# A change to a kernel

A Trainium2 kernel in raw Bass. Each change is traced through the code before it is run; then its result is given, and at the end why.

## The inputs

From the reference program:

~~~python
D_MODEL = 1024
BATCH = 1
SEQ = 256
DEPTH = 2
MLA_HEADS = 8
MLA_NOPE = 64
MLA_ROPE = 32
MLA_QK = MLA_NOPE + MLA_ROPE
MLA_V = 64
MLA_Q_RANK = 384
MLA_KV_RANK = 256
ROPE_BASE = 10000.0
Q_BLOCK = 128
GLA_HEADS = 4
GLA_DK = 64
GLA_DV = 128
GLA_GATE_RANK = 16
GLA_TAU = 16.0
GLA_CHUNK = 64
S5_CH = 512
S5_GROUP = 16
S5_GROUPS = S5_CH // S5_GROUP
S5_STATE = 64
S5_DT_MIN = 0.001
S5_DT_MAX = 0.1
N_BRANCH = 3
BRANCH_W = 512
D_FF = 4 * D_MODEL
EPS = 1e-6
IN_SIZES = (MLA_Q_RANK, MLA_KV_RANK, MLA_ROPE,
            GLA_HEADS * GLA_DK, GLA_HEADS * GLA_DK, GLA_HEADS * GLA_DV, GLA_GATE_RANK, GLA_HEADS * GLA_DV,
            S5_CH,
            N_BRANCH * D_MODEL)
D_IN = sum(IN_SIZES)
DEPTH_2 = 1
HEAD_DIM = 64
HEADS_PER_GROUP = 8
DILATED_GROUPS = ((128, 1), (512, 4), (2048, 16))
N_GROUPS = len(DILATED_GROUPS)
N_ATTN_HEADS = N_GROUPS * HEADS_PER_GROUP
ATTN_W = N_ATTN_HEADS * HEAD_DIM
ATTN_OUT_W = HEADS_PER_GROUP * HEAD_DIM
BLOCK = 128
RMS_EPS = 1e-6
def setup_inputs(seed=0):
    out = dict(first_inputs(seed))
    for name, value in second_inputs(seed + 1).items():
        if name != "x":
            out[name + "_2"] = value
    return out
def setup_inputs(seed=0):
    import zlib
    import numpy as np
    out = dict(_drawn_inputs(seed))
    spreads = {}
    factors = {'mla_q_norm_g': 8.0,
     'mla_kv_norm_g': 8.0,
     'mla_q_head_g': 8.0,
     'mla_k_head_g': 8.0,
     'gla_b_gate': 2.752,
     'gla_out_g': 5.876,
     's5_lam_re': 64.0,
     's5_b_re': 3.423,
     's5_b_im': 3.375,
     's5_c_re': 3.444,
     's5_c_im': 3.448,
     's5_b_glu': 48.772,
     'gate_b': 8.0,
     'rel_bias_table_2': 8.005,
     'b_glu_2': 18.075,
     'b_dw_2': 9.731,
     'b_conv_ln_2': 18.719,
     'b_conv_out_2': 12.407,
     'g_post_ffn_2': 8.524,
     'g_pre_mix_2': 6.216,
     'g_conv_ln_2': 6.663,
     'g_post_mix_2': 7.252}
    for name, (base, spread) in spreads.items():
        noise = np.random.default_rng([zlib.crc32(name.encode()), seed]).standard_normal(out[name].shape)
        drawn = base * np.exp(spread * noise) if base else spread * noise
        out[name] = __import__('jax').numpy.asarray(drawn.astype(out[name].dtype))
    for name, factor in factors.items():
        out[name] = (out[name] * factor).astype(out[name].dtype)
    return out
~~~

## The kernel

This version passes the check below. Parts that the changes do not touch are left out, as marked.

~~~python
import numpy as np
P = 128
T = 256
NT = T // P
DM = 1024
KD = DM // P
DEPTH = 2
HEADS, NOPE, ROPE, VD = 8, 64, 32, 64
QK = NOPE + ROPE
QR, KVR = 384, 256
GH, GDK, GDV, GRANK, CHUNK = 4, 64, 128, 16, 64
S5C, S5G, S5I, S5N = 512, 32, 16, 64
# ... lines 13 to 32 left out
ROWS = {}
def _rows():
    at = 0
# ... lines 36 to 43 left out
def shape_constants():
    f = np.float32
    parts, where, at = [], {}, 0
# ... lines 47 to 89 left out
def first_slabs():
    s = [("w_in", 0, KD, c, n) for c, n in Z_COLS]
    s += [("w_in", 4 * P * (i % 2), 4, C_GV + 256 * (i // 2), 256) for i in range(4)]
    gates = [("w_in", 0, KD, C_GATE + P * gate_tile(i), P) for i in range(24)]
# ... lines 94 to 103 left out
    up = [[("w_ff1", 0, KD, P * (2 * c + i), P) for i in range(2)] for c in range(FF // 256)]
    down = [[("w_ff2", P * (2 * c + i), 1, 0, DM) for i in range(2)] for c in range(FF // 256)]
    s += up[0]
# ... lines 107 to 117 stand in the diff
    import concourse.bass as bass
    from concourse import mybir
    from concourse.alu_op_type import AluOpType as ALU
    ACT = mybir.ActivationFunctionType
    AX = mybir.AxisListType
# ... lines 123 to 136 stand in the diff
    NU = U_FF + NCH
    PG_BANKS = 3
    ctx = ExitStack()
    with ctx:
# ... lines 141 to 144 left out
        def sig(name, per, base=0):
            return Signal(sem(name), per, base)
        xt = sb("xt", [P, NT, DM])
        hN = sb("hN", [P, KD, T])
        h_hi = sb("h_hi", [P, KD, T], f32r)
        h_lo = sb("h_lo", [P, KD, T], f32r)
# ... lines 151 to 160 left out
        rows = sb("rows", [P, P])
        cols = sb("cols", [P, P])
        def C(name, p0=0, p1=P):
            at, n = where[name]
            return cst[p0:p1, at:at + n]
# ... lines 166 to 211 left out
        ps = ctx.enter_context(nc.psum_tensor("ps", [P, 8 * 512], f32))
        def bank(i):
            return ps[:, 512 * i:512 * i + 512]
        def pair(i):
            return bank(i).rearrange("p (a t) -> p a t", a=2)
        PG = [bank(i) for i in range(PG_BANKS)]
        PY = bank(3)
        PA = [bank(4 + i) for i in range(4)]
        PAall = ps[:, 2048:4096]
        NP = KD // 2
# ... lines 222 to 229 left out
        def ps_h(j):
            return PAall[:, T * j:T * j + T]
# ... lines 232 to 234 left out
        used = sig("used", NS, 1)
# ... lines 236 to 248 left out
        ht_ps = sig("ht_ps", 2 * NP)
        tm_out = sig("tm_out", 6)
        hf_ok = sig("hf_ok", 2 * NP)
        hh_ok = sig("hh_ok", NP)
        hl_ok = sig("hl_ok", NP)
# ... lines 254 to 303 left out
        x_mid = sig("x_mid", NP)
        ff_sq = sig("ff_sq", NCH)
        rows_zero = sig("rows_zero", 0)
        x_end = sig("x_end", NP, NP)
# ... lines 308 to 312 left out
        def col(name, i=0, p0=0, p1=P):
            at = ROWS[name][0] + i
            return cols[p0:p1, at:at + 1]
        def slab_w(i, part):
            w, r0, kt, c0, n = SLABS[i]
# ... lines 318 to 324 stand in the diff
        NC2 = FFN2 // 256
        second = ExitStack()
        q2 = sb("q2", [P, 12, T], c=second)
        k2 = sb("k2", [P, 12, T], c=second)
        v2 = sb("v2", [P, NT, ATTN_W], c=second)
        BB = sb("BB", [P, 24, 2 * P], c=second)
        Up = sb("Up", [P, KD, CONVW - 1 + T], c=second)
        CA = sb("CA", [P, KD, T], c=second)
# ... lines 333 to 336 left out
        wc = sb("wc", [P, KD, CONVW], c=second)
        nb2 = sb("nb2", [P, 16], c=second)
        st2 = sb("st2", [P, 64], c=second)
        second.close()
# ... lines 341 to 351 stand in the diff
        brow_out = sig("brow_out", 0)
        bb_in = sig("bb_in", 0)
        cols2_ps = sig("cols2_ps", 0)
        cols2_ok = sig("cols2_ok", 0)
# ... lines 356 to 384 left out
        def col2(name, i=0):
            at = ROWS2[name][0] + i
            return cols[:, at:at + 1]
# ... lines 388 to 396 left out
        S_AT, PT_AT = 2048, 3072
        def o2_ps(pr):
            return reverse(PY[:, 0:T].rearrange("p (n c) -> p n c", c=P))
        def norm_rows(act, A_, l, k, b):
# ... lines 401 to 404 left out
            A_(nt[:, c], nt[:, c], ACT.Ln, scale=1.0 / DM, bias=C("eps")).then_inc(norm_ln.s, 1)
            act.wait_ge(norm_ln.s, norm_ln(l, n))
            A_(nt[:, c], nt[:, c], ACT.Exp, scale=-0.5).then_inc(norm_rs.s, 1)
        def norm_diag(dve, V, l, k):
            for b in range(NT):
                c = slice(2 * k + b, 2 * k + b + 1)
                dve.wait_ge(norm_rs.s, norm_rs(l, 2 * k + b + 1))
                V.tensor_scalar(dg[:, b, :], C("ident"), nt[:, c], None, ALU.mult).then_inc(dg_ok.s, 1)
        def norm_h(dve, V, l, gain_col, gain):
            for j in range(KD):
                if j % 2 == 0:
                    dve.wait_ge(ht_ps.s, ht_ps(l, j // 2 + 1))
# ... lines 417 to 426 stand in the diff
                    ins.then_inc(hl_ok.s, 1)
        def x_to_h(pe, MM, l, k):
            for b in range(NT):
                pe.wait_ge(dg_ok.s, dg_ok(l, 2 * k + b + 1))
                for j in range(KD):
                    last = MM(PAall[:, T * j + P * b:T * j + P * b + P], xt[:, b, P * j:P * j + P], dg[:, b, :],
                              start=True, stop=True)
                    if b == 1 and j % 2:
                        last.then_inc(ht_ps.s, 1)
        def down(MM, l, w, f, k, first_k, last_k):
            wh, wl = (x[:, 0, :] for x in w)
            for b in range(NT):
                tb = slice(P * b, P * b + P)
                for x, y, n in ((f_hi[f], wh, 0), (f_hi[f], wl, 1), (f_lo[f], wh, 2)):
                    for h in range(2):
                        last = MM(ps_tok(2 * b + h), x[:, k, tb], y[:, 512 * h:512 * h + 512],
                                  start=first_k and n == 0, stop=last_k and n == 2, skip_group_check=True)
# ... lines 444 to 483 stand in the diff
            sp.wait_ge(stored.s, 16 * NT)
# ... lines 485 to 491 stand in the diff
                nc.gpsimd.tensor_tensor(out=w_lo[i % RING][:, 0:kt * n], in0=raw[i % RING][:, 0:kt * n],
                                        in1=w_hi[i % RING][:, 0:kt * n], op=ALU.subtract).then_inc(lo_done.s, 1)
        def act_second(act):
# ... lines 495 to 497 left out
            def link(ins):
                step[0] += 1
                ins.then_inc(step2_a.s, 1)
                act.wait_ge(step2_a.s, step[0])
            def prep(upto):
# ... lines 503 to 509 stand in the diff
                    act.wait_ge(used.s, used(L, max(i - RING + 1, 0)))
                    A_(w_hi[i % RING][:, 0:kt * n], raw[i % RING][:, 0:kt * n], ACT.Copy).then_inc(hi_done.s, 1)
            def evacuate(u, last, writes):
                prep(last + RING)
                act.wait_ge(used.s, used(L, last + 1))
# ... lines 515 to 518 left out
            def rms(src, n, dst, eps="eps"):
                act.preload_act_table_set("natural_log_exp_and_others")
                link(A_(dst, src, ACT.Ln, scale=1.0 / n, bias=C(eps)))
                return A_(dst, dst, ACT.Exp, scale=-0.5)
            def pre_norm(k):
                for b in range(NT):
                    if k == 1:
                        act.wait_ge(x_end.s, x_end(L, 2 * b + 2 - NP))
# ... lines 527 to 532 stand in the diff
                    if b == 0:
                        act.wait_ge(tm_out.s, tm_out(L, 3 * k - 1))
                    else:
                        act.wait_ge(used.s, used(L, slab + 1))
                    c = slice(4 + b, 5 + b)
                    link(A_(sqt[:, b, :], ps_half(b), ACT.Square, accum_out=nt[:, c]))
# ... lines 539 to 545 stand in the diff
                    act.wait_ge(glu_ok.s, j - 1)
# ... lines 547 to 553 stand in the diff
                    d = dst[:, 2 * u:2 * u + 2, :].rearrange("p a t -> p (a t)").rearrange("p (n c) -> p n c", c=P)
                    evacuate(V0 + u, J0 + 2 * u + 1, [(d, src if r else reverse(src), ACT.Copy, {})])
            for u in range(6):
                evacuate(V_V + u, J_V + 2 * u + 1,
                         [(v2[:, :, 256 * u:256 * u + 256], pair((V_V + u) % 3), ACT.Copy, {})])
# ... lines 559 to 562 left out
            A_(rs[:, T:2 * T], PY[:, 0:T], ACT.Copy, scale=1.0 / DM).then_inc(mu_ok.s, 1)
            act.wait_ge(xc_ok.s, 1)
            A_(sq[:, :, :], CA[:, :, :], ACT.Square).then_inc(lsq_ok.s, 1)
# ... lines 566 to 589 left out
            for n in range(16):
# ... lines 591 to 594 left out
                A_(PT2[n % 2][:, 0:w], ps[:, PT_AT:PT_AT + w], ACT.Copy).then_inc(pt2_ok.s, 1)
                if n + 1 < 16:
                    exps(n + 1)
                if n % 4 == 3:
                    u = n // 4
                    b = pair((V_CO + u) % 3)
                    evacuate(V_CO + u, J_CO + 2 * u + 1, [
                        (hN[:, 2 * u + i, :], b[:, i, :], ACT.Identity,
                         dict(scale=0.5, bias=col2("b_conv_out", 2 * u + i)))
                        for i in range(2)])
            take_pair(3)
            prep(J_FF + 1)
# ... lines 607 to 618 stand in the diff
                u = V_FF + 2 * c
                th, gt, up_ = ffb[c % 2]
                evacuate(u, up2_at(c) + 1, [(gt, pair(u % 3), ACT.Copy, {}),
                                            (th, pair(u % 3), ACT.Tanh, dict(scale=0.5))])
                evacuate(u + 1, up2_at(c) + 3, [(up_, pair((u + 1) % 3), ACT.Copy, {})])
            prep(N2)
            post_norm(2, N2 - 1)
        def dve_second(dve):
            V = nc.vector
            step = [0]
            def link(ins):
                step[0] += 1
                ins.then_inc(step2_d.s, 1)
                dve.wait_ge(step2_d.s, step[0])
            def tt(out, a, b, op):
                return V.tensor_tensor(out=out, in0=a, in1=b, op=op)
            def stt(out, a, s, b, op0, op1):
                return V.scalar_tensor_tensor(out=out, in0=a, scalar=s, in1=b, op0=op0, op1=op1)
            def post_norm(k):
                for i in range(4):
                    b = i // 2
                    if i % 2 == 0:
                        dve.wait_ge(post_rs.s, 2 * (k - 1) + b + 1)
                    stt(tok(sqt, i), ps_tok(i), nt[:, 4 + b:5 + b], gp[:, k - 1, 512 * (i % 2):512 * (i % 2) + 512],
# ... lines 643 to 662 stand in the diff
                stt(Up[:, j, CONVW - 1:], fr[:, j % 2, 1, :], 1.0, fr[:, j % 2, 0, :], ALU.add, ALU.mult)\
                    .then_inc(glu_ok.s, 1)
            HALF = KD // 2
            for j in range(HALF):
                glu(j)
            for first_tile in (0, HALF):
# ... lines 669 to 684 stand in the diff
                .then_inc(xc_ok.s, 1)
            dve.wait_ge(xc_ok.s, 1)
# ... lines 687 to 691 left out
            for p in range(NP):
                stt(piece(CA, p), piece(sq, p), 1.0, piece(CA, p), ALU.add, ALU.mult).then_inc(hf_ok.s, 1)
            def maxima(n):
# ... lines 695 to 701 left out
                stt(dst, S3, 0.125, bias, ALU.mult, ALU.add).then_inc(s2_rd.s, 1)
# ... lines 703 to 705 left out
            def normalise(n):
                w = 3 * P * (n % 2 + 1)
                dve.wait_ge(p2_ex.s, n + 1)
# ... lines 709 to 715 stand in the diff
                if n + 1 < 16:
                    if n >= 1:
# ... lines 718 to 720 left out
            dve.wait_ge(evac.s, evac(L, V_CO + 4))
            stt(gc, gc, 1.0, hN[:, :, :], ALU.add, ALU.mult).then_inc(co_ok.s, 1)
            dve.wait_ge(co_ok.s, 1)
            dve.wait_ge(used.s, used(L, J_AO + 4))
            stt(g, g, 1.0, PAall.rearrange("p (a t) -> p a t", t=T), ALU.add, ALU.mult).then_inc(ao_ok.s, 1)
            dve.wait_ge(ao_ok.s, 1)
            for p in range(NP):
                tt(piece(g, p), piece(g, p), piece(gc, p), ALU.add).then_inc(hf_ok.s, 1)
# ... lines 729 to 735 stand in the diff
                if c >= 2:
                    dve.wait_ge(used.s, used(L, down2_at(c - 2) + 2))
                link(stt(gt, th, 1.0, gt, ALU.add, ALU.mult))
                link(tt(gt, gt, up_, ALU.mult))
                link(V.tensor_scalar(f_hi[c % 2][:, :, :], gt, 0.5, None, ALU.mult))
                stt(f_lo[c % 2][:, :, :], gt, 0.5, f_hi[c % 2][:, :, :], ALU.mult, ALU.subtract).then_inc(ff2_ok.s, 1)
            post_norm(2)
        def pe_second(pe):
            MM = nc.tensor.matmul
            ones = C("ones")
            def split_mm(out, w, x, first_k, last_k, skip=False):
                MM(out, w[0], x[0], start=first_k, stop=False, skip_group_check=skip)
# ... lines 748 to 754 stand in the diff
                return slab2(i, w_hi), slab2(i, w_lo)
            def product32(i, out, c0, x, fresh=None):
                w, _ = weights(i)
                kt = SL2[i][2]
                for k in range(kt):
                    if fresh is not None and k % 2 == 0:
                        pe.wait_ge(hf_ok.s, hf_ok(L, NP * fresh + k // 2 + 1))
                    last = MM(out, w[:, k, c0:c0 + P], x[:, k, :], start=k == 0, stop=k == kt - 1)
                return last
            def free(u):
                pe.wait_ge(evac.s, evac(L, max(u - PG_BANKS + 1, 0)))
            def product(i, out, c0, x_hi, x_lo, fresh=None):
                wh, wl = weights(i)
# ... lines 768 to 774 stand in the diff
            def token_major(out, w, half):
# ... lines 776 to 784 stand in the diff
                    last = MM(out, ones, x[:, j, :], start=j == 0, stop=j == n - 1)
                return last
            def tiles(J0, V0, lo, hi):
                for t in range(lo, hi):
# ... lines 789 to 815 stand in the diff
            def scores(n):
                h, b = n // 2, n % 2
                w = P * (b + 1)
                rr_ = slice(64 * (h % 2), 64 * (h % 2) + 64)
                if n:
                    pe.wait_ge(s2_rd.s, n)
                for g in range(3):
                    t = (8 * g + h) // 2
                    at = S_AT + w * g
# ... lines 825 to 862 left out
            for s in range(4):
                for m in range(2):
                    last = product32(J_AO + s, pair(4 + s)[:, m, :], P * m, o2)
                last.then_inc(used.s, 1)
            pe.wait_ge(ao_ok.s, 1)
# ... lines 868 to 874 stand in the diff
                    if k == KD - 1 and i < 3:
                        last.then_inc(tm_out.s, 1)
                last.then_inc(used.s, 1)
            x_to_h(pe, MM, L, 1)
            def up(c):
                for s in range(2):
                    u = V_FF + 2 * c + s
# ... lines 882 to 888 stand in the diff
                    up(c + 1)
                pe.wait_ge(ff2_ok.s, c + 1)
                for k in range(2):
                    wh, wl = weights(down2_at(c) + k)
# ... lines 893 to 899 left out
        def _(sp):
            sp.wait_ge(rows_zero.s, 1)
            sp.dma_start(cst[:, :], consts_dram).then_inc(consts_in.s, 16)
            for b in range(NT):
# ... lines 904 to 910 stand in the diff
                            src = src.rearrange("o (j g) n -> (o j) (g n)", g=2)
                        elif name == "s5_d":
                            src = src.rearrange("o (q g) i -> (o q) (g i)", q=4)
                        elif "head_g" in name:
                            pass
                        else:
                            src = src.rearrange("o (j p) -> (o j) p", p=P)
                        sp.dma_start(rows[at:at + n, 0:src.shape[1]], src).then_inc(vec_in.s, 16)
                    sp.dma_start(dtr[:, 0:2], A["s5_log_dt"][one].rearrange("o (j g) -> (o j) g", g=2))\
                      .then_inc(vec_in.s, 16)
                    sp.dma_start(wg, A["gla_w_gate"][one].rearrange("o r n -> (o r) n")).then_inc(vec_in.s, 16)
                def load(i):
                    w, r0, kt, c0, n = SLABS[i]
                    src = A[w][one, r0:r0 + kt * P, c0:c0 + n].rearrange("o (k p) n -> (o p) k n", p=P)
# ... lines 925 to 927 left out
                    if j < 0 or is_split(SLABS[j]):
                        sp.wait_ge(lo_done.s, lo_done(l, SPN[max(j + 1, 0)]))
                    else:
                        sp.wait_ge(used.s, used(l, j + 1))
                    if i == 4:
                        for r, name in enumerate(("s5_b_re", "s5_b_im")):
                            for g in range(2):
                                mat = A[name][one].rearrange("o (j g) n i -> (o g) n j i", g=2)[g]
                                sp.dma_start(Bn[64 * g:64 * g + 64, r, :, :], mat).then_inc(mat_in.s, 16)
                        for r, name in enumerate(("s5_c_re", "s5_c_im")):
                            mat = A[name][one].rearrange("o (q g) i n -> (o g i) q n", q=4)
                            sp.dma_start(Cn[:, r, :, :], mat).then_inc(mat_in.s, 16)
# ... lines 940 to 947 stand in the diff
            for l in range(DEPTH):
                for i in range(NS):
                    _, _, kt, _, n = SLABS[i]
                    if not is_split(SLABS[i]):
                        continue
                    pool.wait_ge(hi_done.s, hi_done(l, SPN[i + 1]))
                    pool.wait_ge(used.s, used(l, max(i - RING + 1, 0)))
# ... lines 955 to 959 left out
        def _(act):
            step = [0]
            def link(ins, l):
                step[0] += 1
                ins.then_inc(act_step.s, 1)
                act.wait_ge(act_step.s, act_step(l, step[0]))
# ... lines 966 to 968 left out
            for l in range(DEPTH):
                step[0] = 0
                ready = [0]
                def prep(upto):
                    while ready[0] < min(upto, NS):
# ... lines 974 to 977 left out
                        _, _, kt, _, n = SLABS[i]
# ... lines 979 to 1163 left out
        def _(dve):
# ... lines 1165 to 1167 left out
            def link(ins):
                step[0] += 1
                ins.then_inc(dve_step.s, 1)
                dve.wait_ge(dve_step.s, dve_step(lay[0], step[0]))
            def tt(out, a, b, op):
                return V.tensor_tensor(out=out, in0=a, in1=b, op=op)
            def stt(out, a, s, b, op0, op1):
                return V.scalar_tensor_tensor(out=out, in0=a, scalar=s, in1=b, op0=op0, op1=op1)
# ... lines 1176 to 1181 left out
            for l in range(DEPTH):
# ... lines 1183 to 1379 left out
                for n in (1, 2):
                    src = d1 if n == 1 else d0[:, 1, :, :]
# ... lines 1382 to 1436 left out
                for i in range(4):
                    if i < 3:
                        dve.wait_ge(tm_out.s, tm_out(l, i + 1))
                    else:
                        dve.wait_ge(used.s, used(l, I_OUT + KD))
                    stt(tok(xt, i), ps_tok(i), 0.5, tok(xt, i), ALU.mult, ALU.add).then_inc(x_mid.s, 1)
                norm_diag(dve, V, l, 1)
                norm_lo(dve, stt, l, col, "norm2_g")
                for c in range(NCH):
                    f = fr[:, c % 2, :, :]
                    dve.wait_ge(evac.s, evac(l, U_FF + c + 1))
                    if c >= 2:
                        dve.wait_ge(used.s, used(l, down_at(c - 2) + 2))
# ... lines 1450 to 1455 stand in the diff
                    else:
                        dve.wait_ge(used.s, used(l, NS))
                    tt(tok(xt, i), ps_tok(i), tok(xt, i), ALU.add).then_inc(x_end.s, 1)
# ... lines 1459 to 1461 left out
        def _(pe):
# ... lines 1463 to 1467 left out
            def weights(l, i):
                if not is_split(SLABS[i]):
                    pe.wait_ge(loaded[i % RING].s, loaded[i % RING](l, 16 * (i // RING + 1)))
                    return slab_w(i, raw), None
                pe.wait_ge(lo_done.s, lo_done(l, SPN[i + 1]))
                return slab_w(i, w_hi), slab_w(i, w_lo)
            def product32(l, i, out, c0, n, x, x0=0, fresh=None):
                w = slab_w(i, raw)
                kt = SLABS[i][2]
                for k in range(kt):
                    if fresh is not None and k % 2 == 0:
                        pe.wait_ge(hf_ok.s, hf_ok(l, NP * fresh + k // 2 + 1))
                    last = MM(out, w[:, k, c0:c0 + n], x[:, x0 + k, :], start=k == 0, stop=k == kt - 1)
                return last
            def free(l, u):
                pe.wait_ge(evac.s, evac(l, max(u - PG_BANKS + 1, 0)))
            def product(l, i, out, c0, n, x_hi, x_lo, x0=0, fresh=None):
                wh, wl = slab_w(i, w_hi), slab_w(i, w_lo)
                kt = SLABS[i][2]
                for k in range(kt):
                    if fresh is not None and k % 2 == 0:
                        pe.wait_ge(hl_ok.s, hl_ok(l, k // 2 + 1))
                    last = split_mm(out, (wh[:, k, c0:c0 + n], wl[:, k, c0:c0 + n]),
                                    (x_hi[:, x0 + k, :], x_lo[:, x0 + k, :]), k == 0, k == kt - 1)
                return last
            def token_major(out, w, half):
                for b in range(NT):
                    tb = slice(P * b, P * b + P)
                    for k in range(4):
                        last = MM(out[:, b, :], hN[:, 4 * half + k, tb], w[:, k, :],
                                  start=half == 0 and k == 0 and b == 0, stop=half == 1 and k == 3,
                                  skip_group_check=True)
                return last
            pe.wait_ge(consts_in.s, 16)
            for l in range(DEPTH):
# ... lines 1503 to 1516 left out
                nc.tensor.transpose(PY[:, 0:N_ROWS], rows[0:N_ROWS, :], C("ident", 0, N_ROWS)[:, 0:N_ROWS])
                nc.tensor.transpose(PY[:, P:P + SJ], dtr[:, 2:2 + P], C("ident", 0, SJ)[:, 0:SJ])\
# ... lines 1519 to 1637 left out
                        last = nc.tensor.transpose(PA[1][:, c:c + P], e3[:, t, P * b:P * b + P], C("ident"))
# ... lines 1639 to 1730 left out
                for k in range(KD):
                    w, _ = weights(l, I_OUT + k)
# ... lines 1733 to 1739 left out
                    last.then_inc(used.s, 1)
                x_to_h(pe, MM, l, 1)
                def up(c):
                    for m in range(2):
                        i = up_at(c) + m
                        weights(l, i)
                        if m == 0:
                            free(l, U_FF + c)
                        product(l, i, pair((U_FF + c) % 3)[:, m, :], 0, P, h_hi, h_lo,
# ... lines 1749 to 1754 stand in the diff
                    for k in range(2):
                        down(MM, l, weights(l, down_at(c) + k), c % 2, k, c == 0 and k == 0, c == NCH - 1 and k == 1)
# ... lines 1757 to 1759 left out
HD2, ATTN_W, CONVW, FFN2 = 64, 1536, 31, 2816
EPS_LN = 1e-5
ROWS2 = {}
def _rows2():
    at = 0
    for name, n in (("g_pre_mix", 8), ("b_glu", 16), ("b_dw", 8), ("g_conv_ln", 8), ("b_conv_ln", 8),
                    ("b_conv_out", 8), ("g_post_mix", 8), ("g_pre_ffn", 8), ("g_post_ffn", 8)):
        ROWS2[name] = (at, n)
        at += n
    return at
N_ROWS2 = _rows2()
# ... lines 1771 to 1809 left out
def kernel(**inputs):
# ... lines 1811 to 1817 left out
    arrays, A = {"shape_constants_dram": table}, {}
    consts = nc.dram_tensor("shape_constants_dram", table.shape, f32, kind="ExternalInput").ap()
    for name in _INS + _INS2:
        a = _np.ascontiguousarray(inputs[name])
        arrays[f"in_{name}_dram"] = a
        A[name] = nc.dram_tensor(f"in_{name}_dram", a.shape, _mybir.dt.from_np(a.dtype), kind="ExternalInput").ap()
    out = nc.dram_tensor("out_dram", (1, T, DM), f32, kind="ExternalOutput").ap()
    arrays["distance_table_dram"] = distance_table()
    oneh = nc.dram_tensor("distance_table_dram", (99, 408), f32, kind="ExternalInput").ap()
    scratch = nc.dram_tensor("bias_rows_dram", (24, 384), f32, kind="Internal").ap()
# ... lines 1828 to 1830 left out
~~~

## The check

Each version is built for the chip and then run in the instruction-level simulator with its race detector on. The run must end, and the outputs must be finite and agree with the reference within bounds. A version can fail by a data race, a semaphore race, a deadlock, NaN or inf, wrong values, a read of memory that it has not written, or a refusal by the build. The simulator fills memory that was never written with NaN and refuses most reads of bytes that still belong to an earlier tile.

## Change 1, to the kernel above

~~~diff
--- before.py
+++ after.py
@@ -107,11 +107,12 @@
     for c in range(len(up)):
         s += (up[c + 1] if c + 1 < len(up) else []) + down[c]
     return s
-SPLIT = ("w_ff1", "w_ff2", "w_ffn_in", "w_ffn_out")
-def split_counts(slabs):
+SPLIT = ("w_ff1", "w_ff2")
+SPLIT2 = ("w_in", "w_ffn_in", "w_ffn_out")
+def split_counts(slabs, names):
     n = [0]
     for w, *_ in slabs:
-        n.append(n[-1] + (w in SPLIT))
+        n.append(n[-1] + (w in names))
     return n
 def build(nc, A, consts_dram, oneh_dram, where, out_dram, scratch):
     from contextlib import ExitStack
@@ -123,14 +124,17 @@
     f32, f32r, i32 = mybir.dt.float32, mybir.dt.float32r, mybir.dt.int32
     SLABS = first_slabs()
     NS = len(SLABS)
-    SPN = split_counts(SLABS)
+    SPN = split_counts(SLABS, SPLIT)
     def is_split(slab):
         return slab[0] in SPLIT
+    def is_split2(slab):
+        return slab[0] in SPLIT2
     I_Z, I_GV, I_GATE, I_UQ, I_GLU, I_UKV = 0, 19, 23, 39, 43, 45
     I_BRC, I_BRB, I_BRA, I_OUT, I_FF = 47, 55, 63, 67, 75
     def gate_slab(i):
         return I_GATE + i if i < 16 else I_BRC + 4 + i - 16 if i < 20 else I_BRB + 4 + i - 20
     NCH = FF // 256
+    C_TAB = 5
     U_Z, U_GV, U_GATE, U_GG, U_UQ, U_GLU, U_QS, U_UKV, U_KS, U_GATE0, U_FF = 0, 10, 12, 20, 21, 25, 27, 31, 37, 41, 45
     def gate_use(u):
         return U_GATE + u if u < 8 else U_GATE0 + u - 8
@@ -318,7 +322,7 @@
             return part[i % RING][:, 0:kt * n].rearrange("p (k n) -> p k n", k=kt)
         SL2 = second_slabs()
         N2 = len(SL2)
-        SPN2 = split_counts(SL2)
+        SPN2 = split_counts(SL2, SPLIT2)
         L = DEPTH
         J_GLU, J_Q, J_K, J_V, J_GATE, J_CO, J_AO, J_MO, J_FF = 0, 16, 28, 40, 52, 68, 76, 80, 88
         V_GLU, V_Q, V_K, V_V, V_GATE, V_CO, V_FF = 0, 8, 14, 20, 26, 34, 38
@@ -341,11 +345,12 @@
         oneh = PT2[0][0:99, 0:384]
         tabl = PT2[0][0:99, 384:408]
         brow = PT2[1][0:24, 0:384]
-        wdw = q2[0:CONVW, 0:4, :].rearrange("p a t -> p (a t)")
+        wdw = k2[0:CONVW, 0:4, :].rearrange("p a t -> p (a t)")
         ffb = [[Sb[0][:, 0:512], PT2[0][:, 0:512], BB[:, 0:2, :].rearrange("p a t -> p (a t)")],
                [Sb[1][:, 0:512], PT2[1][:, 0:512], BB[:, 2:4, :].rearrange("p a t -> p (a t)")]]
         ffb = [[x.rearrange("p (a t) -> p a t", a=2) for x in y] for y in ffb]
         tab_in = sig("tab_in", 0)
+        tab_z = sig("tab_z", 0)
         vec2_in = sig("vec2_in", 0)
         brow_ps = sig("brow_ps", 0)
         brow_ok = sig("brow_ok", 0)
@@ -417,10 +422,10 @@
                 ins = V.tensor_scalar(hN[:, j, :], ps_h(j), gain_col(gain, j), None, ALU.mult)
                 if j % 2:
                     ins.then_inc(hf_ok.s, 1)
-        def norm_lo(dve, stt, l, gain_col, gain):
+        def norm_lo(dve, stt, l, gain_col, gain, at=0):
             for j in range(KD):
                 if j % 2 == 0:
-                    dve.wait_ge(hh_ok.s, hh_ok(l, j // 2 + 1))
+                    dve.wait_ge(hh_ok.s, hh_ok(l, at + j // 2 + 1))
                 ins = stt(h_lo[:, j, :], ps_h(j), gain_col(gain, j), h_hi[:, j, :],
                           ALU.mult, ALU.subtract)
                 if j % 2:
@@ -444,40 +449,42 @@
                         if last_k and n == 2 and 2 * b + h < 3:
                             last.then_inc(tm_out.s, 1)
             last.then_inc(used.s, 1)
+        def second_tables(sp):
+            for name, (at, n) in ROWS2.items():
+                src = A[name + "_2"][0:1].rearrange("o (j p) -> (o j) p", p=P)
+                sp.dma_start(rows[at:at + n, :], src).then_inc(vec2_in.s, 16)
+            sp.dma_start(oneh, oneh_dram[:, 0:384]).then_inc(tab_in.s, 16)
+            for g in range(3):
+                sp.dma_start(tabl[33 * g:33 * g + 32, :], oneh_dram[33 * g:33 * g + 32, 384:408]).then_inc(tab_z.s, 16)
+            for g in range(3):
+                sp.dma_start(tabl[33 * g + 32:33 * g + 33, :], oneh_dram[33 * g + 32:33 * g + 33, 384:408])\
+                    .then_inc(tab_in.s, 16)
+            sp.dma_start(wdw, A["w_dw_2"][0]).then_inc(tab_in.s, 16)
+        def second_bias(sp):
+            for g in range(3):
+                sp.dma_start(tabl[33 * g:33 * g + 32, 8 * g:8 * g + 8],
+                             A["rel_bias_table_2"][:, 8 * g:8 * g + 8]).then_inc(tab_in.s, 16)
+        def second_band(sp, part):
+            n = 6
+            band = bass.AP(scratch.tensor, 384 * n * part, [[1, P], [384, n], [1, 2 * P]])
+            sp.dma_start(BB[:, n * part:n * part + n, :], band).then_inc(bb_in.s, 16)
         def sp_second(sp):
             for i in range(N2):
                 w, r0, kt, c0, n = SL2[i]
                 j = i - RING
-                if j < 0 or is_split(SL2[j]):
+                if j < 0 or is_split2(SL2[j]):
                     sp.wait_ge(lo_done.s, lo_done(L, SPN2[max(j + 1, 0)]))
                 else:
                     sp.wait_ge(used.s, used(L, j + 1))
                 src = A[w + "_2"][0, r0:r0 + kt * P, c0:c0 + n].rearrange("(k p) n -> p k n", p=P)
                 sp.dma_start(slab2(i, raw), src).then_inc(loaded[i % RING].s, 16)
-                if i == 1:
-                    for name, (at, n_) in ROWS2.items():
-                        src = A[name + "_2"][0:1].rearrange("o (j p) -> (o j) p", p=P)
-                        sp.dma_start(rows[at:at + n_, :], src).then_inc(vec2_in.s, 16)
-                if i == 2:
-                    sp.wait_ge(x_end.s, x_end(L, 0))
-                    sp.dma_start(oneh, oneh_dram[:, 0:384]).then_inc(tab_in.s, 16)
-                    sp.dma_start(tabl, oneh_dram[:, 384:408]).then_inc(tab_in.s, 16)
-                    sp.wait_ge(tab_in.s, 32)
-                    for g in range(3):
-                        sp.dma_start(tabl[33 * g:33 * g + 32, 8 * g:8 * g + 8],
-                                     A["rel_bias_table_2"][:, 8 * g:8 * g + 8]).then_inc(tab_in.s, 16)
-                    sp.dma_start(wdw, A["w_dw_2"][0]).then_inc(tab_in.s, 16)
                 if i == J_CO:
                     sp.wait_ge(conv_ok.s, 1)
                     for r, name in enumerate(("g_post_mix_2", "g_post_ffn_2")):
                         spread = bass.AP(A[name].tensor, 0, [[0, P], [1, DM]])
                         sp.dma_start(gp[:, r, :], spread).then_inc(gp_in.s, 16)
-                if i == 10:
-                    sp.wait_ge(brow_ok.s, 1)
-                    sp.dma_start(scratch, brow).then_inc(brow_out.s, 16)
-                    sp.wait_ge(brow_out.s, 16)
-                    band = bass.AP(scratch.tensor, 0, [[1, P], [384, 24], [1, 2 * P]])
-                    sp.dma_start(BB[:, :, :], band).then_inc(bb_in.s, 16)
+                if i == 2:
+                    sp.wait_ge(x_end.s, x_end(L, 0))
             for b in range(NT):
                 sp.wait_ge(post_ok.s, 4 + 2 * b + 2)
                 sp.dma_start(out_dram[0, P * b:P * b + P, :], xt[:, b, :]).then_inc(stored.s, 16)
@@ -485,7 +492,7 @@
         def pool_second(pool):
             for i in range(N2):
                 _, _, kt, _, n = SL2[i]
-                if not is_split(SL2[i]):
+                if not is_split2(SL2[i]):
                     continue
                 pool.wait_ge(hi_done.s, hi_done(L, SPN2[i + 1]))
                 pool.wait_ge(used.s, used(L, max(i - RING + 1, 0)))
@@ -503,7 +510,7 @@
                 while ready[0] < min(upto, N2):
                     i = ready[0]
                     ready[0] += 1
-                    if not is_split(SL2[i]):
+                    if not is_split2(SL2[i]):
                         continue
                     _, _, kt, _, n = SL2[i]
                     act.wait_ge(loaded[i % RING].s, loaded[i % RING](L, 16 * (i // RING + 1)))
@@ -527,6 +534,13 @@
                     else:
                         act.wait_ge(post_ok.s, 2 * b + 2)
                     norm_rows(act, A_, L, k - 1, b)
+            def h_rounded(k, gain):
+                for j in range(KD):
+                    if j % 2 == 0:
+                        act.wait_ge(ht_ps.s, ht_ps(L, NP * k + j // 2 + 1))
+                    ins = A_(h_hi[:, j, :], ps_h(j), ACT.Copy, scale=col2(gain, j))
+                    if j % 2:
+                        ins.then_inc(hh_ok.s, 1)
             def post_norm(k, slab):
                 act.preload_act_table_set("natural_log_exp_and_others")
                 for b in range(NT):
@@ -539,7 +553,8 @@
                     link(A_(nt[:, c], nt[:, c], ACT.Ln, scale=1.0 / DM, bias=C("eps4" if k == 1 else "eps")))
                     A_(nt[:, c], nt[:, c], ACT.Exp, scale=-0.5).then_inc(post_rs.s, 1)
             pre_norm(1)
-            act.wait_ge(cols2_ok.s, 1)
+            act.wait_ge(cols2_ok.s, 4)
+            h_rounded(0, "g_pre_mix")
             for j in range(KD):
                 b = pair((V_GLU + j) % 3)
                 if j >= 2:
@@ -547,7 +562,6 @@
                 evacuate(V_GLU + j, J_GLU + 2 * j + 1, [
                     (fr[:, j % 2, 0, :], b[:, 0, :], ACT.Identity, dict(bias=col2("b_glu", j))),
                     (fr[:, j % 2, 1, :], b[:, 1, :], ACT.Tanh, dict(scale=0.5, bias=nb2[:, j:j + 1]))])
-            act.wait_ge(cols2_ok.s, 2)
             for r, (V0, J0, dst) in enumerate(((V_Q, J_Q, q2), (V_K, J_K, k2))):
                 for u in range(6):
                     src = PG[(V0 + u) % 3].rearrange("p (n c) -> p n c", c=P)
@@ -607,12 +621,7 @@
             post_norm(1, J_FF - 1)
             prep(J_FF + 2)
             pre_norm(2)
-            for j in range(KD):
-                if j % 2 == 0:
-                    act.wait_ge(ht_ps.s, ht_ps(L, NP + j // 2 + 1))
-                ins = A_(h_hi[:, j, :], ps_h(j), ACT.Copy, scale=col2("g_pre_ffn", j))
-                if j % 2:
-                    ins.then_inc(hh_ok.s, 1)
+            h_rounded(1, "g_pre_ffn")
             for c in range(NC2):
                 if c >= 2:
                     act.wait_ge(ff2_ok.s, c - 1)
@@ -643,20 +652,9 @@
                         ALU.mult, ALU.mult).then_inc(post_pr.s, 1)
                     dve.wait_ge(post_pr.s, 4 * (k - 1) + i + 1)
                     tt(tok(xt, i), tok(xt, i), tok(sqt, i), ALU.add).then_inc(post_ok.s, 1)
-            dve.wait_ge(cols2_ps.s, 1)
-            link(V.tensor_copy(cols[:, 0:N_ROWS2], PY[:, 0:N_ROWS2]))
-            a = ROWS2["b_glu"][0] + KD
-            link(V.tensor_scalar(nb2[:, 0:8], cols[:, a:a + 8], 0.5, None, ALU.mult))
-            a = ROWS2["b_conv_ln"][0]
-            V.tensor_scalar(nb2[:, 8:16], cols[:, a:a + 8], 0.5, None, ALU.mult).then_inc(cols2_ok.s, 1)
-            dve.wait_ge(cols2_ok.s, 1)
+            dve.wait_ge(cols2_ok.s, 4)
             norm_diag(dve, V, L, 0)
-            norm_h(dve, V, L, col2, "g_pre_mix")
-            dve.wait_ge(brow_ps.s, 1)
-            V.tensor_copy(brow, PA[1][0:24, 0:384]).then_inc(brow_ok.s, 1)
-            dve.wait_ge(cols2_ps.s, 2)
-            V.tensor_copy(wc[:, :, :].rearrange("p j k -> p (j k)"), PA[3][:, 0:KD * CONVW]).then_inc(cols2_ok.s, 1)
-            dve.wait_ge(cols2_ok.s, 2)
+            norm_lo(dve, stt, L, col2, "g_pre_mix")
             link(V.memset(Up[:, :, 0:CONVW - 1], 0.0))
             def glu(j):
                 dve.wait_ge(evac.s, evac(L, V_GLU + j + 1))
@@ -669,16 +667,16 @@
                 dve.wait_ge(glu_ok.s, first_tile + HALF)
                 for k in range(CONVW):
                     for j in range(first_tile, first_tile + HALF):
-                        x, w = Up[:, j, k:k + T], wc[:, j, k:k + 1]
+                        x, w, acc = Up[:, j, k:k + T], wc[:, j, k:k + 1], PAall[:, T * j:T * j + T]
                         if k == 0:
-                            ins = V.tensor_scalar(CA[:, j, :], x, w, None, ALU.mult)
+                            ins = V.tensor_scalar(acc, x, w, None, ALU.mult)
                         else:
-                            ins = stt(CA[:, j, :], x, w, CA[:, j, :], ALU.mult, ALU.add)
+                            ins = stt(acc, x, w, acc, ALU.mult, ALU.add)
                     link(ins)
                     if first_tile == 0 and k % 4 == 3 and k < 16:
                         glu(HALF + k // 4)
             for j in range(KD):
-                ins = V.tensor_scalar(CA[:, j, :], CA[:, j, :], 0.5, col2("b_dw", j), ALU.mult, ALU.add)
+                ins = V.tensor_scalar(CA[:, j, :], PAall[:, T * j:T * j + T], 0.5, col2("b_dw", j), ALU.mult, ALU.add)
             ins.then_inc(conv_ok.s, 1)
             dve.wait_ge(mu_ok.s, 1)
             tt(CA[:, :, :], CA[:, :, :], rs[:, T:2 * T].unsqueeze(1).to_broadcast([P, KD, T]), ALU.subtract)\
@@ -709,7 +707,7 @@
                 link(V.reciprocal(st2[:, 40 + n:41 + n], st2[:, 20 + n:21 + n]))
                 V.tensor_scalar(Sb[n % 2][:, 0:w], Sb[n % 2][:, 0:w], st2[:, 40 + n:41 + n], None, ALU.mult)\
                     .then_inc(p2_ok.s, 1)
-            dve.wait_ge(bb_in.s, 16)
+            dve.wait_ge(bb_in.s, 64)
             maxima(0)
             for n in range(16):
                 normalise(n)
@@ -729,7 +727,7 @@
             dve.wait_ge(gp_in.s, 32)
             post_norm(1)
             norm_diag(dve, V, L, 1)
-            norm_lo(dve, stt, L, col2, "g_pre_ffn")
+            norm_lo(dve, stt, L, col2, "g_pre_ffn", NP)
             for c in range(NC2):
                 th, gt, up_ = ffb[c % 2]
                 dve.wait_ge(evac.s, evac(L, V_FF + 2 * c + 2))
@@ -748,7 +746,7 @@
                 MM(out, w[0], x[1], start=False, stop=False, skip_group_check=skip)
                 return MM(out, w[1], x[0], start=False, stop=last_k, skip_group_check=skip)
             def weights(i):
-                if not is_split(SL2[i]):
+                if not is_split2(SL2[i]):
                     pe.wait_ge(loaded[i % RING].s, loaded[i % RING](L, 16 * (i // RING + 1)))
                     return slab2(i, raw), None
                 pe.wait_ge(lo_done.s, lo_done(L, SPN2[i + 1]))
@@ -768,7 +766,7 @@
                 kt = SL2[i][2]
                 for k in range(kt):
                     if fresh is not None and k % 2 == 0:
-                        pe.wait_ge(hl_ok.s, hl_ok(L, k // 2 + 1))
+                        pe.wait_ge(hl_ok.s, hl_ok(L, NP * fresh + k // 2 + 1))
                     last = split_mm(out, (wh[:, k, c0:c0 + P], wl[:, k, c0:c0 + P]),
                                     (x_hi[:, k, :], x_lo[:, k, :]), k == 0, k == kt - 1)
                 return last
@@ -776,9 +774,11 @@
                 for b in range(NT):
                     tb = slice(P * b, P * b + P)
                     for k in range(4):
-                        last = MM(out[:, b, :], hN[:, 4 * half + k, tb], w[:, k, :],
-                                  start=half == 0 and k == 0 and b == 0, stop=half == 1 and k == 3,
-                                  skip_group_check=True)
+                        x, first_k = 4 * half + k, half == 0 and k == 0 and b == 0
+                        MM(out[:, b, :], h_hi[:, x, tb], w[0][:, k, :], start=first_k, stop=False, skip_group_check=True)
+                        MM(out[:, b, :], h_hi[:, x, tb], w[1][:, k, :], start=False, stop=False, skip_group_check=True)
+                        last = MM(out[:, b, :], h_lo[:, x, tb], w[0][:, k, :], start=False,
+                                  stop=half == 1 and k == 3, skip_group_check=True)
                 return last
             def sums(x, n, out):
                 for j in range(n):
@@ -789,27 +789,19 @@
                     u = V0 + t // 2
                     if t % 2 == 0:
                         free(u)
-                    product32(J0 + t, pair(u % 3)[:, t % 2, :], 0, CA if J0 == J_CO else hN,
-                              fresh=(0 if J0 == J_GLU else 1) if t == 0 and J0 in (J_GLU, J_CO) else None)\
-                        .then_inc(used.s, 1)
-            pe.wait_ge(x_end.s, x_end(L, 0))
-            pe.wait_ge(vec2_in.s, 16 * len(ROWS2))
-            nc.tensor.transpose(PY[:, 0:N_ROWS2], rows[0:N_ROWS2, :], C("ident", 0, N_ROWS2)[:, 0:N_ROWS2])\
-                .then_inc(cols2_ps.s, 1)
+                    if J0 == J_CO:
+                        last = product32(J0 + t, pair(u % 3)[:, t % 2, :], 0, CA, fresh=None if t else 0)
+                    else:
+                        last = product(J0 + t, pair(u % 3)[:, t % 2, :], 0, h_hi, h_lo,
+                                       fresh=0 if t == 0 and J0 == J_GLU else None)
+                    last.then_inc(used.s, 1)
             x_to_h(pe, MM, L, 0)
-            tiles(J_GLU, V_GLU, 0, 4)
-            pe.wait_ge(tab_in.s, 16 * 6)
-            MM(PA[1][0:24, 0:384], tabl, oneh, start=True, stop=True).then_inc(brow_ps.s, 1)
-            for j in range(KD):
-                last = nc.tensor.transpose(PA[3][:, CONVW * j:CONVW * j + CONVW], wdw[:, P * j:P * j + P],
-                                           C("ident", 0, CONVW)[:, 0:CONVW])
-            last.then_inc(cols2_ps.s, 1)
-            tiles(J_GLU, V_GLU, 4, 16)
+            tiles(J_GLU, V_GLU, 0, 16)
             tiles(J_Q, V_Q, 0, 12)
             tiles(J_K, V_K, 0, 12)
             for t in range(12):
                 u = V_V + t // 2
-                w, _ = weights(J_V + t)
+                w = weights(J_V + t)
                 if t % 2 == 0:
                     free(u)
                 token_major(pair(u % 3), w, t % 2).then_inc(used.s, 1)
@@ -868,7 +860,7 @@
             for k in range(KD):
                 w, _ = weights(J_MO + k)
                 if k % 2 == 0:
-                    pe.wait_ge(hf_ok.s, hf_ok(L, NP * 2 + k // 2 + 1))
+                    pe.wait_ge(hf_ok.s, hf_ok(L, NP + k // 2 + 1))
                 for i in range(4):
                     last = MM(ps_tok(i), G2[:, k, P * (i // 2):P * (i // 2) + P], w[:, 0, 512 * (i % 2):512 * (i % 2) + 512],
                               start=k == 0, stop=k == KD - 1)
@@ -882,7 +874,7 @@
                     free(u)
                     for m in range(2):
                         product(up2_at(c) + 2 * s + m, pair(u % 3)[:, m, :], 0, h_hi, h_lo,
-                                fresh=None if c or s or m else 0).then_inc(used.s, 1)
+                                fresh=None if c or s or m else 1).then_inc(used.s, 1)
             up(0)
             for c in range(NC2):
                 if c + 1 < NC2:
@@ -904,7 +896,8 @@
                 sp.dma_start(xt[:, b, :], A["x"][0, P * b:P * b + P, :]).then_inc(x_in.s, 16)
             for l in range(DEPTH):
                 one = slice(l, l + 1)
-                def vectors():
+                def vectors(v):
+                    one = slice(v, v + 1)
                     for name, (at, n) in ROWS.items():
                         src = A[name][one]
                         if name.startswith("s5_lam"):
@@ -940,8 +933,23 @@
                     sp.dma_start(slab_w(i, raw), src).then_inc(loaded[i % RING].s, 16)
                 for i in range(NS):
                     load(i)
-                    if i == 1:
-                        vectors()
+                    if i == 1 and l == 0:
+                        vectors(0)
+                    if i == I_FF + 6:
+                        sp.wait_ge(x_mid.s, x_mid(l, 4))
+                        if l + 1 < DEPTH:
+                            vectors(l + 1)
+                        else:
+                            second_tables(sp)
+                    if i == I_FF + 8 and l == DEPTH - 1:
+                        sp.wait_ge(tab_z.s, 48)
+                        second_bias(sp)
+                    if i == I_FF + 24 and l == DEPTH - 1:
+                        sp.wait_ge(brow_ok.s, 1)
+                        sp.dma_start(scratch, brow).then_inc(brow_out.s, 16)
+                    if i - I_FF in (28, 32, 36, 40) and l == DEPTH - 1:
+                        sp.wait_ge(brow_out.s, 16)
+                        second_band(sp, (i - I_FF - 28) // 4)
             sp_second(sp)
         @block.gpsimd
         def _(pool):
@@ -1450,6 +1458,18 @@
                     link(tt(f, f, f, ALU.mult))
                     link(V.tensor_copy(f_hi[c % 2][:, :, :], f))
                     split_lo(f_lo[c % 2][:, :, :], f, f_hi[c % 2][:, :, :]).then_inc(ff_sq.s, 1)
+                    if l == DEPTH - 1 and c == C_TAB:
+                        dve.wait_ge(brow_ps.s, 1)
+                        V.tensor_copy(brow, PY[0:24, 0:384]).then_inc(brow_ok.s, 1)
+                    if l == DEPTH - 1 and c == C_TAB + 1:
+                        dve.wait_ge(cols2_ps.s, 1)
+                        V.tensor_copy(cols[:, 0:N_ROWS2], PY[:, 256:256 + N_ROWS2]).then_inc(cols2_ok.s, 1)
+                        V.tensor_copy(wc[:, :, :].rearrange("p j k -> p (j k)"), PY[:, 0:KD * CONVW]).then_inc(cols2_ok.s, 1)
+                        dve.wait_ge(cols2_ok.s, 2)
+                        a = ROWS2["b_glu"][0] + KD
+                        V.tensor_scalar(nb2[:, 0:8], cols[:, a:a + 8], 0.5, None, ALU.mult).then_inc(cols2_ok.s, 1)
+                        a = ROWS2["b_conv_ln"][0]
+                        V.tensor_scalar(nb2[:, 8:16], cols[:, a:a + 8], 0.5, None, ALU.mult).then_inc(cols2_ok.s, 1)
                 for i in range(4):
                     if i < 3:
                         dve.wait_ge(tm_out.s, tm_out(l, 3 + i + 1))
@@ -1749,6 +1769,17 @@
                                 fresh=None if c or m else 0).then_inc(used.s, 1)
                 up(0)
                 for c in range(NCH):
+                    if l == DEPTH - 1 and c == C_TAB:
+                        pe.wait_ge(tab_in.s, 16 * 8)
+                        MM(PY[0:24, 0:384], tabl, oneh, start=True, stop=True).then_inc(brow_ps.s, 1)
+                    if l == DEPTH - 1 and c == C_TAB + 1:
+                        pe.wait_ge(brow_ok.s, 1)
+                        pe.wait_ge(vec2_in.s, 16 * len(ROWS2))
+                        for j in range(KD):
+                            nc.tensor.transpose(PY[:, CONVW * j:CONVW * j + CONVW], wdw[:, P * j:P * j + P],
+                                                C("ident", 0, CONVW)[:, 0:CONVW])
+                        nc.tensor.transpose(PY[:, 256:256 + N_ROWS2], rows[0:N_ROWS2, :],
+                                            C("ident", 0, N_ROWS2)[:, 0:N_ROWS2]).then_inc(cols2_ps.s, 1)
                     if c + 1 < NCH:
                         up(c + 1)
                     pe.wait_ge(ff_sq.s, ff_sq(l, c + 1))
~~~

### Trace

1. The diff in order.
 - `SPLIT2` adds `w_in`; `is_split2` and `C_TAB = 5` are new.
 - `wdw` moves from q2 to k2; semaphore `tab_z` is new.
 - `norm_lo` gains `at`.
 - `second_tables`, `second_bias` and `second_band` replace blocks in `sp_second`.
 - ACT gains `h_rounded`; waits on `cols2_ok` become 4.
 - DVE: table copies leave `dve_second`, `norm_lo` replaces `norm_h`, the convolution accumulates in `PAall`, and `bb_in` becomes 64.
 - PE: hi/lo products, new `hl_ok`/`hf_ok` indices, table work removed.
 - Layer SP: `vectors(v)` moves ahead; tables load from I_FF+6.
 - Layer DVE and PE do the tables at c = 5 and 6, in PY (bank 3).

2. Does the prefetch of `vectors(1)` overwrite live data? It is issued after `sp.wait_ge(x_mid.s, x_mid(l, 4))`. The fourth x_mid increment follows DVE's wait on `used(l, I_OUT + KD)`, so PE is past the transposes of `rows` and `dtr` and past the gates. `cols` is not written by it. Layer 0 issues vectors(0) and vectors(1); layer 1 issues the tables instead: one vec_in set per layer, as before.

3. Table semaphores. tab_in gets oneh 1, tail rows 3, wdw 1, bias 3: eight DMAs, 128, and PE waits `16 * 8`. tab_z gets three, 48, and SP waits 48 before the bias overwrites part of those rows. Both waits ask for full totals, which is the condition the Trainium skill's DMA page sets for landed data. The rows written are 33g..33g+31 and 33g+32 for g = 0, 1, 2, all 99. vec2_in is nine DMAs, and the wait is `16 * len(ROWS2)`.

4. Can the table steps deadlock? Slabs run up(0), then up(c+1), down(c). Before c = 5 PE has consumed 2 + 20 slabs, I_FF+0..21. The matmul needs DMAs issued by I_FF+8. DVE at c = 5 increments ff_sq first, then waits brow_ps, which PE issued before up(6). SP blocks at I_FF+24 on brow_ok, which needs no slab above 21. At c = 6 PE waits brow_ok and vec2_in; up(6) was already issued at c = 5, so DVE reaches its own c = 6. No cycle.

5. PY banks. FF products use PG banks 0..2 and the down product uses ps_tok, which x_mid and x_end read with the widths of `PAall`. The bias result is PY[0:24, 0:384]; transposes reach 31·8 = 248 columns, and 256..335 for 80 rows. PE waits brow_ok before overwriting; DVE waits cols2_ps, carried by the last transpose. The Trainium skill on TensorE says matmuls finish in program order, so that one increment covers the group.

6. Does rewriting `cols` in FF hurt a reader? The last printed use is norm2_g: ACT for h_hi, which DVE awaits through hh_ok, and DVE itself in norm_lo. c = 6 comes after both. cols2_ok goes 1, 2, DVE waits 2 before reading cols, then 3, 4; ACT and DVE later wait 4.

7. Bias bands. brow_ok, the scratch store, then `brow_out` 16 before each of four bands at I_FF+28, 32, 36, 40. FF has 64 slabs, so all four are issued. The offset is 384·6·part, six rows each, BB[6·part : 6·part+6]. The last element of a row is 127 + 255 = 382, below 384. bb_in totals 64 and DVE waits 64.

8. Second-stack buffers now written during FF: PT2, k2, wc, nb2, BB. Could they lie over a buffer that FF still uses? Of FF's printed buffers (xt, h_hi, h_lo, f_hi, f_lo, fr, dg, nt), xt, h_hi and h_lo are allocated with no `c=`, on the stack that stays open, so they are not in the memory shared between the two. The allocations of the others are left out; nothing printed shows an overlap.

9. The removed PE wait on x_end. x_to_h(L, 0) still waits dg_ok(L, 1), raised by DVE after its four x_end adds in its in-order queue. Those adds read PAall, so PE's overwrite follows them. The x_to_h(l, 1) call relies on dg_ok after the x_mid adds in the same way.

10. Indices. h_rounded(0) raises hh_ok 1..4 above the L base, h_rounded(1) 5..8; norm_lo waits with at = 0 and NP. hl_ok: GLU `fresh=0` waits 1..4, FF `fresh=1` waits 5..8. hf_ok loses norm_h's four, so CA takes 1..4 (`fresh=None if t else 0`) and MO takes `NP + k // 2 + 1`, 5..8. All agree.

11. Who prepares the w_in halves? `evacuate(u, last)` runs prep(last + RING) first. For j = 0 it prepares slabs 0..RING; slab RING waits used(L, 1), which PE gives after slab 0, already prepared. For `last` = 2j+1 the highest slab waits used(L, last), before the evacuated slab's own count. Pool follows hi_done. PE waits lo_done through `weights`. Gate evacuations are left out, but the same helper carries them. Slabs of 4·256 or 8·128 are 1024 columns, as for FF.

12. token_major: start only at half 0, k 0, b 0. The b = 1 half finds cleared bits in the bank and overwrites, then accumulates. Three products per k; stop is on the last. h_lo is complete because GLU waited hl_ok 4.

13. Convolution in PAall. DVE starts after norm_lo, which waited all hh_ok, so ACT's reads are done; PE's x_to_h writes are done. Operands are Up in SBUF and acc in PSUM, one tensor input from PSUM, fp32 out: legal under the Trainium skill on PSUM. Each k ends in link(ins), covering the four tiles. Does PE write banks 4..7 meanwhile? GLU, Q, K and V use PG. `scores(0)` has no wait when n = 0 and writes at S_AT = 2048, bank 4. Its call is left out. ACT's order puts the mean copy from PY, then xc_ok and the square, ahead of the exponentials, which fits sums before scores. The printed lines show no conflict.

14. Weighing. Counts, orders and operand rules agree. The riskiest new access is the DVE accumulation in PAall: its start is closed by hh_ok in norm_lo, its end rests on unseen placement after conv_ok. Second is the early write of second-stack buffers, held by `x_mid(l, 4)`. The forecast is a pass, with a data race as the remaining danger.

Verdict before the run: it passes the check (chance of passing: 75 in 100).

### Result

The version passed the check. It also gave the right result on a Trainium2 chip.

## Why change 1 passed

A near version deadlocked:

~~~text
DeadlockException: Deadlock detected!
simulate(): machine quiescent with 57 timeline(s) still parked — deadlock:
  core 0 I-12230: parked on SemWait { wait: SyncWait { sync_type: semaphore, id: 121, ant_name: Some("hf_ok"), wait_mode: sem_ge_imm, wait_value: Some(21), wait_reg: None }, receive_overhead_ns: 29 }
  core 0 I-1597: parked on SemWait { wait: SyncWait { sync_type: semaphore, id: 103, ant_name: Some("hi_done"), wait_mode: sem_ge_imm, wait_value: Some(197), wait_reg: None }, receive_overhead_ns: 8 }
[cut]
~~~

From that version to this one:

~~~diff
--- before.py
+++ after.py
@@ -791,5 +791,5 @@
                         free(u)
                     if J0 == J_CO:
-                        last = product32(J0 + t, pair(u % 3)[:, t % 2, :], 0, CA, fresh=None if t else 1)
+                        last = product32(J0 + t, pair(u % 3)[:, t % 2, :], 0, CA, fresh=None if t else 0)
                     else:
                         last = product(J0 + t, pair(u % 3)[:, t % 2, :], 0, h_hi, h_lo,
@@ -861,5 +861,5 @@
                 w, _ = weights(J_MO + k)
                 if k % 2 == 0:
-                    pe.wait_ge(hf_ok.s, hf_ok(L, NP * 2 + k // 2 + 1))
+                    pe.wait_ge(hf_ok.s, hf_ok(L, NP + k // 2 + 1))
                 for i in range(4):
                     last = MM(ps_tok(i), G2[:, k, P * (i // 2):P * (i // 2) + P], w[:, 0, 512 * (i % 2):512 * (i % 2) + 512],
~~~

The count most easily broken was `hf_ok`. The signal is declared `sig("hf_ok", 2 * NP)`, eight per layer, so with NP = 4 the second block starts at 16. The change replaces `norm_h`, which raised it four times there, by `norm_lo`, which raises `hl_ok`. The CA loop now gives 17 to 20 and the later `g` loop 21 to 24. Every wait counted from the old order had to move down by four.

The passing lines do this: `fresh=None if t else 0` waits 17 to 20 for CA, and `hf_ok(L, NP + k // 2 + 1)` waits 21 to 24 before the MO products.

The near version kept `fresh=None if t else 1`, so the first CA product waits 16 + 4 + 1 = 21. The message names exactly `hf_ok` with 21. That increment comes only from the `g` loop, after `evac(L, V_CO + 4)`, which needs the CA products: a cycle. Its second hunk would wait 25 where 24 is the total; not run, since PE stops earlier. The Pool wait on `hi_done` 197 is likely downstream.

The rule, from the code and message: a wait must name a count that increments not depending on it can reach.

The trace in hindsight. The forecast was right. Step 10 decided it: "`hf_ok` loses norm_h's four", CA 1..4 and MO 5..8, which recounts as 17 to 20 and 21 to 24. Step 14 named the PAall accumulation as riskiest instead; the result settles its open doubt about a data race there, for this version. Step 8 rested on left-out allocations, step 11 partly on left-out gate evacuations, and step 13 on the left-out call of `scores`.

To carry over. When a change removes a producer of a counting semaphore that several stages share, recount every later wait on it against the increments that remain, and check that the awaited increment does not itself depend on the waiter.
